# A change to a kernel

A Trainium2 kernel in raw Bass. Each change is traced through the code before it is run; then its result is given, and at the end why.

## The inputs

From the reference program:

~~~python
D_MODEL = 1024
BATCH = 1
SEQ = 256
DEPTH = 1
DEC_BATCH = 1
DEC_SEQ = 1024
PAST_LEN = 512
GRID_W = 64
D_A = D_MODEL
A_GROUPS = 4
A_CHUNK = 128
D_B = D_MODEL
POOL_WINDOWS = (2, 4, 8, 16)
B_GROUPS = len(POOL_WINDOWS)
B_GW = D_B // B_GROUPS
RET_HEADS = 4
RET_DV = D_MODEL // RET_HEADS
RET_DK = RET_DV // 2
RET_CHUNK = 128
PEER_HEADS = 8
PEER_NKEYS = 128
PEER_EXPERTS = PEER_NKEYS * PEER_NKEYS
PEER_DKEY = 256
PEER_TOPK = 16
PEER_BLOCK = 128
N_BRANCH = 3
EPS = 1e-6
IN_SPLITS = (D_A, D_A, D_B, RET_HEADS * RET_DK, RET_HEADS * RET_DK, RET_HEADS * RET_DV,
             RET_HEADS * RET_DV, RET_HEADS * RET_DV, N_BRANCH * D_MODEL)
IN_COLS = sum(IN_SPLITS)
IN_OFFSETS = tuple(int(o) for o in np.cumsum(IN_SPLITS)[:-1])
kernel_name = 'hybrid_gmlp_pool_retention_peer_flow_step'
_drawn_inputs = setup_inputs
def setup_inputs(seed: int = 0) -> dict:
    key = jax.random.key(seed)
    ks = jax.random.split(key, 21)
    f32 = jnp.float32
    nrm = lambda k, shape, s: jax.random.normal(k, shape, f32) * s
    base_logit = jnp.log(2.0 ** (5.0 + jnp.arange(RET_HEADS, dtype=f32)) - 1.0)
    return {
        'x_prompt': nrm(ks[0], (BATCH, SEQ, D_MODEL), 1.0),
        'x_sample': nrm(ks[1], (DEC_BATCH, DEC_SEQ, D_MODEL), 1.0),
        'state_ret': nrm(ks[2], (DEC_BATCH, DEPTH, 2, RET_HEADS, RET_DK, RET_DV), 1.0),
        'c': nrm(ks[3], (DEC_BATCH, D_MODEL), 1.0),
        'c_ctx': nrm(ks[4], (D_MODEL,), 1.0),
        'w_mod': nrm(ks[5], (DEPTH, D_MODEL, 6 * D_MODEL), 0.5 * D_MODEL ** -0.5),
        'b_mod': nrm(ks[6], (DEPTH, 6 * D_MODEL), 0.01),
        'norm_g': 1.0 + nrm(ks[7], (DEPTH, 2, D_MODEL), 0.02),
        'w_in': nrm(ks[8], (DEPTH, D_MODEL, IN_COLS), D_MODEL ** -0.5),
        'w_out': nrm(ks[9], (DEPTH, D_MODEL, D_MODEL), D_MODEL ** -0.5),
        'gmlp_ws': nrm(ks[10], (DEPTH, A_GROUPS, A_CHUNK, A_CHUNK), 0.5 * A_CHUNK ** -0.5),
        'gmlp_b': 1.0 + nrm(ks[11], (DEPTH, A_GROUPS, A_CHUNK), 0.02),
        'gmlp_ln_g': 1.0 + nrm(ks[12], (DEPTH, D_A), 0.02),
        'pool_w': nrm(ks[13], (DEPTH, B_GROUPS, B_GW, B_GW), B_GW ** -0.5),
        'pool_scale': 1.0 + nrm(ks[14], (DEPTH, D_B), 0.02),
        'ret_decay': base_logit[None, None, :] + nrm(ks[15], (DEPTH, 2, RET_HEADS), 0.1),
        'peer_wq': nrm(ks[16], (DEPTH, D_MODEL, PEER_HEADS * PEER_DKEY), D_MODEL ** -0.5),
        'peer_subkeys': nrm(ks[17], (DEPTH, PEER_HEADS, 2, PEER_NKEYS, PEER_DKEY // 2), (PEER_DKEY // 2) ** -0.5),
        'peer_u': nrm(ks[18], (DEPTH, PEER_EXPERTS, D_MODEL), D_MODEL ** -0.5),
        'peer_v': nrm(ks[19], (DEPTH, PEER_EXPERTS, D_MODEL), 0.5),
        'final_norm_g': 1.0 + nrm(ks[20], (D_MODEL,), 0.02),
    }
def setup_inputs(seed=0):
    import zlib
    import numpy as np
    out = dict(_drawn_inputs(seed))
    spreads = {}
    factors = {'gmlp_b': 200.0,
     'gmlp_ln_g': 200.0,
     'pool_scale': 140.678,
     'final_norm_g': 26.975,
     'state_ret': 23.272,
     'peer_wq': 5.366,
     'peer_subkeys': 5.408,
     'peer_u': 6.06,
     'peer_v': 5.387}
    for name, (base, spread) in spreads.items():
        noise = np.random.default_rng([zlib.crc32(name.encode()), seed]).standard_normal(out[name].shape)
        drawn = base * np.exp(spread * noise) if base else spread * noise
        out[name] = __import__('jax').numpy.asarray(drawn.astype(out[name].dtype))
    for name, factor in factors.items():
        out[name] = (out[name] * factor).astype(out[name].dtype)
    return out
~~~

## The kernel

This version passes the check below. Parts that the changes do not touch are left out, as marked.

~~~python
from contextlib import ExitStack, contextmanager
import numpy as np
import concourse.bass as bass
from concourse import mybir
ALU = mybir.AluOpType
ACT = mybir.ActivationFunctionType
AX = mybir.AxisListType
F32 = mybir.dt.float32
U32 = mybir.dt.uint32
ds = bass.ds
P = 128
D = 1024
KD = D // P
CTX = 256
LAT = 1024
T = CTX + LAT
NC = T // P
CC = CTX // P
EPS = 1e-6
GRID_W = 64
WINDOWS = (2, 4, 8, 16)
G = len(WINDOWS)
GW = D // G
HEADS = 4
DK = 128
DV = 256
PH = 8
NK = 128
TOP = 16
SLOTS = 8
UW = 512
LOWEST = -3.0e38
U_MOD, U_A, U_HEAD, U_Z, U_POOL, U_GB, U_OUT = 0, 2, 8, 16, 18, 26, 28
T_HT = 0
T_A = T_HT + 24
T_C = T_A + 60
HEAD_TILES = 26
T_Z = T_C + HEADS * HEAD_TILES
T_POOL = T_Z + 20
T_GB = T_POOL + 20
T_BC = T_GB + 20
T_MT = T_BC + 16
T_END = T_MT + 24
D_MOD = 0
D_LATE = D_MOD + 4
D_MIX = D_LATE + 16
D_PW = D_MIX + 20
D_OUT = D_PW + 20
D_END = D_OUT + 20
TMP_A = 0
TMP_C = TMP_A + 20
TMP_HEAD = 15
TMP_GB = TMP_C + HEADS * TMP_HEAD
LATE_AFTER = (1, 3, 5, 7)
SEGS = ((0, 2, 0), (2, 4, 1), (6, 4, 1))
def box_matrix(n, w):
    a, b = w // 2, w - 1 - w // 2
    at = np.arange(n)
    return ((at[:, None] >= at[None, :] - a) & (at[:, None] <= at[None, :] + b)).astype(np.float64)
def pool_constants():
    rows = LAT // GRID_W
    lat = np.zeros((G, 2, P, LAT // P, UW), np.float32)
    ctx = np.zeros((P, G, CC, CTX), np.float32)
    for g, w in enumerate(WINDOWS):
        r, c = box_matrix(rows, w), box_matrix(GRID_W, w)
        m = np.kron(r / r.sum(0), c / c.sum(0)) - np.eye(LAT)
        lat[g] = m.reshape(LAT // P, P, 2, UW).transpose(2, 1, 0, 3)
        m = box_matrix(CTX, w)
        m = m / m.sum(0) - np.eye(CTX)
        ctx[:, g] = m.reshape(CC, P, CTX).transpose(1, 0, 2)
    return lat.reshape(2 * G, P, KD * UW), ctx.reshape(P, G * CC * CTX)
def pool_sources(g, half):
    w = WINDOWS[g]
    a, b = w // 2, w - 1 - w // 2
    rows = LAT // GRID_W
    first, last = half * rows // 2 - a, (half + 1) * rows // 2 - 1 + b
    return range(max(first, 0) // 2, min(last, rows - 1) // 2 + 1)
class Steps:
    def __init__(self, eng, sem, gate):
        self.eng, self.sem, self.gate, self.base, self.n = eng, sem, gate, 0, 0
    def wait(self, sem, value):
        if isinstance(value, int):
            if value > 0:
                self.eng.wait_ge(sem, value)
        else:
            self.eng.wait_ge(sem, value)
            self.eng.sem_inc(self.gate, 1)
    def step(self, ins):
        self.n += 1
        return ins.then_inc(self.sem, 1)
    def settle(self):
        self.wait(self.sem, self.base + self.n)
    def link(self, ins):
        self.step(ins)
        self.settle()
    @contextmanager
    def loop(self, trips, per_trip):
        base, n = self.base, self.n
        with self.eng.Fori(0, trips) as i:
            if per_trip:
                self.base = base + i * per_trip
            yield i
            assert self.n - n == per_trip, (self.n - n, per_trip)
        self.base, self.n = base, n + per_trip * trips
def build(nc, a):
    with ExitStack() as ctx:
        def sb(name, shape, dt=F32):
            return ctx.enter_context(nc.sbuf_tensor(name, shape, dt))
        def sem(name):
            return ctx.enter_context(nc.semaphore(name))
        HT0, RING0, GC0, A0, R0, AEND = 0, 10240, 18432, 20480, 30720, 43776
        arena = sb("arena", [P, AEND])
        def view(at, n, text=None, **kw):
            v = arena[:, at:at + n]
            return v.rearrange(text, **kw) if text else v
# ... lines 116 to 120 left out
        A = view(A0, NC * D, "p (c d) -> p c d", c=NC)
        Z = view(R0, NC * D, "p (c d) -> p c d", c=NC)
        PT = view(R0 + NC * D, 2 * T, "p (b t) -> p b t", b=2)
# ... lines 124 to 126 left out
        O = view(R0 + 2 * T + NC * DV, NC * 2 * DV, "p (c r d) -> p c r d", c=NC, r=2)
# ... lines 128 to 131 left out
        S = view(r1 + 768, 8 * DV, "p (g r b d) -> p g r b d", g=2, r=2, b=2)
        slots = view(0, SLOTS * 2 * D, "p (s d) -> p s d", s=SLOTS)
        h2 = view(16384, 2 * D, "p (b d) -> p b d", b=2)
        subk = view(GC0, 2 * PH * NK)
        wq = view(A0, KD * 2 * D, "p (k n) -> p k n", k=KD)
        bc = view(A0 + KD * 2 * D, 6 * D, "p (v j d) -> p v j d", v=3, j=2)
# ... lines 138 to 142 left out
        rowbc = sb("rowbc", [P, D])
# ... lines 144 to 155 left out
        xo = tmp[:, 0:2, :].rearrange("p a n -> p (a n)")
        yb = tmp[:, 2:4, :].rearrange("p a n -> p (a n)")
# ... lines 158 to 182 left out
        def early(n):
            early_at[0] += n
            assert early_at[0] <= NC * P
            return late[:, early_at[0] - n:early_at[0]]
# ... lines 187 to 201 left out
        one = sb("one", [P, 12])
        rsum = sb("rsum", [P, 2, PH])
        ps = ctx.enter_context(nc.psum_tensor("ps", [P, 8, 512], F32))
        names = """in_x in_const ring_0 ring_1 mod_0 mod_1 late_in in_gc in_mctx in_pw in_psc in_state in_fg
            in_subk in_wq xo_in state_out y_stored gt2_stored gt2_back y_sum y_sq
            act_full act_emptied dve_full dve_emptied tmp_free
            silu_done mod_done x_squared x_ms x_std x_normed
            ln_var ln_std ln_done pool_consts decay_in lg_exp lg_u lg_ln lg_done exps_done
            mask_done s_init kt_full kd_done sc_full sm_done qd_done o_full o_done kv_full
            state_done o_ms o_std o_ready row_diag merged
            x1_done idx_done row_free dot_done diag_done ls_done exp_done
            gsm_done vacc_full vacc_free y_ms y_std y_done h2_done h2_trans h2T_done h2_sq
            h2_ms h2_std qp_full qp_done qpT_full qpT_done sc2_full sc2_free
            pe_gate act_gate dve_gate pool_gate sp_gate act_step dve_step pool_step""".split()
        s = {n: sem(n) for n in names}
        row_in = [sem(f"row_in_{i}") for i in range(SLOTS)]
        xr_in = [sem(f"xr_in_{i}") for i in range(2)]
        x1_stored = [sem(f"x1_stored_{i}") for i in range(4)]
        x1_in = [sem(f"x1_in_{i}") for i in range(2)]
        ring_in = [s["ring_0"], s["ring_1"]]
        mod_in = [s["mod_0"], s["mod_1"]] + ring_in
        x1d = nc.dram_tensor("x1_scratch", [NC, P, D], F32, kind="Internal").ap()
        gt2d = nc.dram_tensor("gt2_scratch", [P, 2 * D], F32, kind="Internal").ap()
        block = ctx.enter_context(nc.Block())
        def phases(eng_steps, phase, per_pair):
            for p in range(4):
                phase(p, p % 2, p // 2)
            with eng_steps.loop((NC - 6) // 2, per_pair) as m:
                for par in range(2):
                    phase(m * 2 + 4 + par, par, m + 2)
            for p in range(NC - 2, NC + 1):
                phase(p, p % 2, p // 2)
        def does(p):
            if not isinstance(p, int):
                return True, True
            return p < NC, p >= 1
        def hbuf(p, par):
            return rowbc[:, :] if isinstance(p, int) and p == 0 else h2[:, par, :]
        @block.sync
        def _(sp):
            st = Steps(sp, s["sp_gate"], s["sp_gate"])
            def unit(src, slot, used_by, count):
                sp.wait_ge(s[used_by], count)
                sp.dma_start(ring[:, slot].rearrange("p k n -> p (k n)"), src).then_inc(ring_in[slot], 16)
            def mod_unit(n):
                sp.dma_start(mod_slots[n].rearrange("p k n -> p (k n)"), a["wmod"][n]).then_inc(mod_in[n], 16)
# ... lines 248 to 252 left out
            def late(m):
                sp.wait_ge(s["dve_full"], D_LATE + m)
                sp.dma_start(late_mod.rearrange("p k n -> p (k n)"), a["wlate"][m]).then_inc(s["late_in"], 16)
# ... lines 256 to 265 left out
            with sp.Fori(0, HEADS) as h:
# ... lines 267 to 272 left out
                for r in range(2):
                    sp.dma_start(S[:, 1, r, 0, :], a["state"][r, h]).then_inc(s["in_state"], 16)
                sp.wait_ge(s["state_done"], h * (2 * NC) + 2 * CC)
                for r in range(2):
                    sp.dma_start(a["new_state"][r, h], S[:, 0, r, 0, :]).then_inc(s["state_out"], 16)
            sp.wait_ge(s["ln_done"], 1)
            sp.dma_start(rowbc[:, :], a["psc"]).then_inc(s["in_psc"], 16)
            unit(a["wz"][0], 0, "act_full", T_Z - 5)
            unit(a["wz"][1], 1, "act_full", T_Z - 5)
# ... lines 282 to 296 left out
            sp.wait_ge(s["act_emptied"], T_BC + 4)
            sp.dma_start(gt2d, bc[:, 2].rearrange("p j d -> p (j d)")).then_inc(s["gt2_stored"], 16)
            def load_xr(n):
                sp.dma_start(xr[:, n % 2, :], a["x"][n // 2][:, (n % 2) * UW:(n % 2 + 1) * UW]
                             ).then_inc(xr_in[n % 2], 16)
            def store_x1(n):
                sp.wait_ge(s["x1_done"], n + 1)
                sp.dma_start(x1d[n // 2][:, (n % 2) * UW:(n % 2 + 1) * UW],
                             tmp[:, n % 4, :]).then_inc(x1_stored[n % 4], 16)
                if n + 2 < 2 * NC:
                    load_xr(n + 2)
# ... lines 308 to 314 left out
            for n in range(2):
                sp.wait_ge(x1_stored[n], 16)
            sp.dma_start(hbuf(0, 0), x1d[0]).then_inc(x1_in[0], 16)
            for n in range(2, 2 * NC):
                store_x1(n)
            for n in range(4):
                sp.wait_ge(x1_stored[n], 16 * 2 * NC // 4)
            sp.dma_start(bc[:, 2].rearrange("p j d -> p (j d)"), gt2d).then_inc(s["gt2_back"], 16)
            def phase(p, par, k):
                _, rows = does(p)
                if rows:
                    if not isinstance(p, int) or p > 1:
                        sp.wait_ge(s["y_done"], p - 1)
                    sp.dma_start(xo, x1d[p - 1]).then_inc(s["xo_in"], 16)
                if not isinstance(p, int) or p + 1 < NC:
                    if rows:
                        sp.wait_ge(s["dot_done"], p * P)
                    sp.dma_start(h2[:, 1 - par, :], x1d[p + 1]).then_inc(x1_in[1 - par], 16)
                if isinstance(p, int) and p == 1:
                    sp.dma_start(rowbc[:, :], a["fg"]).then_inc(s["in_fg"], 16)
                if rows:
                    sp.wait_ge(s["y_done"], p)
                    sp.dma_start(a["y"][p - 1], yb).then_inc(s["y_stored"], 16)
            phases(st, phase, 0)
            sp.wait_ge(s["y_stored"], 16 * NC)
            sp.wait_ge(s["state_out"], 16 * 2 * HEADS)
        @block.gpsimd
        def _(pool):
            st = Steps(pool, s["pool_step"], s["pool_gate"])
            g = nc.gpsimd
            st.step(g.memset(ident[:, :], 0.0))
            st.step(g.memset(ones[:, :], 1.0))
            st.step(g.memset(zeros[:, :], 0.0))
            st.step(g.iota(relf, [[1, P]], base=0, channel_multiplier=-1,
                           allow_small_or_imprecise_dtypes=True))
            st.step(g.iota(relb, [[-1, P]], base=0, channel_multiplier=1,
                           allow_small_or_imprecise_dtypes=True))
            st.step(g.iota(rowf, [[1, P]], base=1, channel_multiplier=0,
                           allow_small_or_imprecise_dtypes=True))
            st.step(g.iota(rowb, [[-1, P]], base=P, channel_multiplier=0,
                           allow_small_or_imprecise_dtypes=True))
            st.step(g.iota(colf[:, 0:1], [[0, 1]], base=P - 1, channel_multiplier=-1,
                           allow_small_or_imprecise_dtypes=True))
            st.step(g.iota(colf[:, 1:2], [[0, 1]], base=0, channel_multiplier=1,
                           allow_small_or_imprecise_dtypes=True))
            st.step(g.iota(iota16[:, :], [[1, TOP]], base=0, channel_multiplier=0,
                           allow_small_or_imprecise_dtypes=True))
            st.settle()
            st.step(g.affine_select(out=ident[:, :], in_=ident[:, :], compare_op=ALU.not_equal, fill=1.0,
                                    base=0, pattern=[[-1, P]], channel_multiplier=1))
            st.step(g.tensor_scalar(relf, relf, 0.0, None, ALU.max))
            st.step(g.tensor_scalar(relb, relb, 0.0, None, ALU.max))
            st.settle()
            pool.sem_inc(s["pool_consts"], 1)
            pool.wait_ge(s["exps_done"], 1)
            for h in range(HEADS):
                st.step(g.affine_select(out=mask[:, 0, h, :], in_=mask[:, 0, h, :], compare_op=ALU.is_ge,
                                        fill=0.0, base=0, pattern=[[1, P]], channel_multiplier=-1))
                st.step(g.affine_select(out=mask[:, 1, h, :], in_=mask[:, 1, h, :], compare_op=ALU.is_ge,
                                        fill=0.0, base=0, pattern=[[-1, P]], channel_multiplier=1))
            st.settle()
            pool.sem_inc(s["mask_done"], 1)
            pool.wait_ge(s["dve_full"], D_END)
            def phase(p, par, k):
                if not does(p)[1]:
                    return
                st.wait(s["idx_done"], (p - 1) * PH + PH)
                with st.loop(PH // 2, 2) as pair:
                    for odd in range(2):
                        st.link(g.tensor_copy(
                            stage[:, odd, :],
                            idx[:, p - 1, ds(pair * (2 * TOP) + odd * TOP, TOP)]))
                        for j in range(TOP):
                            st.wait(s["row_free"], (p - 1) * P + pair * (2 * TOP) + (odd * TOP + j + 1))
                            g.indirect_dma_start(
                                out=slots[:, j % SLOTS, :], out_offset=None, in_=a["peer"],
                                in_offset=bass.IndirectOffsetOnAxis(ap=stage[:, odd, j:j + 1], axis=0),
                            ).then_inc(row_in[j % SLOTS], 16)
            phases(st, phase, 2 * PH)
        @block.scalar
        def _(eng):
            st = Steps(eng, s["act_step"], s["act_gate"])
            A_ = nc.scalar.activation
# ... lines 398 to 410 left out
            def full(t):
                st.wait(s["act_full"], t + 1)
# ... lines 413 to 449 left out
            def gates(t0, m0, units, func, drain=False):
                for n in range(units * NC):
                    full(t0 + n)
                    if isinstance(m0, int) and m0 + n < 4:
                        pass
                    elif drain and n < 4:
                        st.wait(s["tmp_free"], m0)
                    else:
                        st.wait(s["tmp_free"], m0 + n - 3)
                    bank = (t0 + n) % 4 if isinstance(t0, int) else None
                    A_(tmp[:, n % 4, :], ps[:, bank, :], func).then_inc(s["act_emptied"], 1)
            gates(T_A + 40, TMP_A, 2, ACT.Sigmoid)
            per_scan = NC * 2
            with st.loop(HEADS, 0) as h:
# ... lines 464 to 480 left out
                for it in range(NC):
# ... lines 482 to 488 left out
                    for r in range(2):
# ... lines 490 to 493 left out
                        A_(ps[:, 2 + r, 0:DV], ps[:, 2 + r, 0:DV], ACT.Square,
                           accum_out=ssq[:, 2 * c + r:2 * c + r + 1]).then_inc(s["o_done"], 1)
                st.wait(s["o_ms"], h + 1)
                A_(rms[:, :], rms[:, :], ACT.Sqrt).then_inc(s["o_std"], 1)
                for n in range(15):
                    loc = 11 + n
# ... lines 500 to 502 left out
                    A_(tmp[:, n % 4, :], ps[:, loc % 4, :],
                       ACT.Silu if n < 10 else ACT.Sigmoid).then_inc(s["act_emptied"], 1)
            eng.wait_ge(s["o_ready"], 1)
            eng.wait_ge(s["state_out"], 16 * 2 * HEADS)
# ... lines 507 to 534 left out
                    full(t)
                    A_(hT[:, k, c0 * P:(c0 + cn) * P], ps[:, t % 4, 0:cn * P],
                       ACT.Copy).then_inc(s["act_emptied"], 1)
            eng.sem_inc(s["qp_done"], 1)
            eng.sem_inc(s["qpT_done"], 1)
            eng.wait_ge(s["dve_emptied"], D_OUT)
            def phase(p, par, k):
                prep, rows = does(p)
                if prep:
                    st.wait(x1_in[par], (k + 1) * 16)
                    st.wait(s["h2_done"], p)
                    for half in range(2):
                        A_(ps[:, 6 + half, :], hbuf(p, par)[:, half * UW:(half + 1) * UW], ACT.Square,
                           accum_out=one[:, half:half + 1]).then_inc(s["h2_sq"], 1)
                    st.wait(s["h2_ms"], p + 1)
                    A_(one[:, 3:4], one[:, 2:3], ACT.Sqrt).then_inc(s["h2_std"], 1)
                    for half in range(2):
                        st.wait(s["h2_trans"], p * 2 + (half + 1))
                        A_(h2T[:, 4 * half:4 * half + 4, :],
                           ps[:, 6 + half, :].rearrange("p (k t) -> p k t", k=4),
                           ACT.Copy).then_inc(s["h2T_done"], 1)
                if rows:
                    st.wait(s["gsm_done"], p)
                def weights(hd, j0, j1):
                    for j in range(j0, j1):
                        n = (p - 1) * P + hd * TOP + j
                        st.wait(s["dot_done"], n + 1)
                        st.link(A_(gelu16[:, j:j + 1], dot16[:, j:j + 1], ACT.Gelu_apprx_tanh))
                        st.link(A_(wgt16[:, j:j + 1], gelu16[:, j:j + 1], ACT.Copy,
                                   scale=gsm[:, ds(hd * TOP + j, 1)]))
                        st.wait(s["row_free"], n + 1)
                        A_(diag[:, j % SLOTS, :], ident[:, :], ACT.Copy,
                           scale=wgt16[:, j:j + 1]).then_inc(s["diag_done"], 1)
                with st.loop(PH, 2 * TOP * rows) as hd:
                    if rows:
                        weights(hd, 0, 2)
                    if prep:
                        st.wait(s["qp_full"], p * PH + hd + 1)
                        A_(qp, ps[:, 2, 0:256], ACT.Copy).then_inc(s["qp_done"], 1)
                    if rows:
                        weights(hd, 2, 4)
                    if prep:
                        st.wait(s["qpT_full"], p * PH + hd + 1)
                        A_(qpT.rearrange("p s t -> p (s t)"), ps[:, 3, 0:256],
                           ACT.Copy).then_inc(s["qpT_done"], 1)
                    if rows:
                        weights(hd, 4, TOP)
                if prep:
                    st.wait(s["ls_done"], p + 1)
                    A_(expd, expd, ACT.Exp).then_inc(s["exp_done"], 1)
                if rows:
                    st.wait(s["y_sum"], p)
                    A_(xo, yb, ACT.Square, accum_out=one[:, 4:5]).then_inc(s["y_sq"], 1)
                    st.wait(s["y_ms"], p)
                    A_(one[:, 7:8], one[:, 6:7], ACT.Sqrt).then_inc(s["y_std"], 1)
            phases(st, phase, 2 * PH * 2 * TOP)
        @block.tensor
        def _(pe):
            st = Steps(pe, s["pe_gate"], s["pe_gate"])
            mm = nc.tensor.matmul
            def group(out, pairs):
                for n, (lhs, rhs) in enumerate(pairs):
                    last = mm(out, lhs, rhs, start=n == 0, stop=n == len(pairs) - 1)
                return last
            def unit_in(slot, pair):
                st.wait(ring_in[slot], (pair + 1) * 16)
            def act_tile(t, n=None, drain=False):
                if isinstance(t, int) and t < 4:
                    return
                st.wait(s["act_emptied"], t if drain else t - 3)
            def dve_tile(t):
                if isinstance(t, int) and t < 4:
                    return
                st.wait(s["dve_emptied"], t - 3)
            def transposed(src, t0):
                for k in range(KD):
                    for n, (c0, cn, _) in enumerate(SEGS):
                        t = t0 + 3 * k + n
                        act_tile(t)
                        for c in range(cn):
                            last = nc.tensor.transpose(ps[:, t % 4, c * P:(c + 1) * P],
                                                       src[:, c0 + c, k * P:(k + 1) * P], ident[:, :])
                        last.then_inc(s["act_full"], 1)
            def project(t0, pair, drain=False, late=None):
                for slot in range(2):
                    unit_in(slot, pair)
# ... lines 621 to 770 left out
            def out_chunk(c):
                for j in range(2):
                    n = 2 * c + j
                    if n >= 2:
                        st.wait(s["dve_emptied"], D_OUT + n - 1)
                    group(ps[:, j, :], [(hT[:, k, c * P:(c + 1) * P], ring[:, j, k, :])
                                        for k in range(KD)]).then_inc(s["dve_full"], 1)
# ... lines 778 to 781 left out
            pe.sem_inc(s["row_free"], SLOTS)
# ... lines 783 to 801 left out
                def sum_rows(hd, j0, j1):
                    for j in range(j0, j1):
                        st.wait(s["diag_done"], (p - 1) * P + hd * TOP + (j + 1))
                        for half in range(2):
                            last = mm(ps[:, half, :], diag[:, j % SLOTS, :],
                                      slots[:, j % SLOTS, D + half * UW:D + (half + 1) * UW],
                                      start=False, stop=False)
                        last.then_inc(s["row_free"], 1)
                def head(hd, odd):
                    n = p * PH + hd
                    if prep:
                        st.wait(s["qp_done"], n + 1)
                        group(ps[:, 2, 0:256], [(h2T[:, k, :], wq[:, k, ds(hd * 256, 256)])
                                                for k in range(KD)]).then_inc(s["qp_full"], 1)
                    if rows:
                        sum_rows(hd, 0, 2)
                    else:
                        out_chunk(CC + hd)
                    if prep:
                        st.wait(s["qp_done"], n + 2)
                        st.wait(s["qpT_done"], n + 1)
                        for side in range(2):
                            last = nc.tensor.transpose(ps[:, 3, side * P:(side + 1) * P],
                                                       qp[:, side * P:(side + 1) * P], ident[:, :])
                        last.then_inc(s["qpT_full"], 1)
                    if rows:
                        sum_rows(hd, 2, 4)
                    if prep:
                        st.wait(s["qpT_done"], n + 2)
                        st.wait(s["sc2_free"], n + 1)
                        for side in range(2):
                            last = mm(ps[:, 4 + odd, side * NK:(side + 1) * NK], qpT[:, side, :],
                                      subk[:, ds(hd * 256 + side * NK, NK)], start=True, stop=True)
                        last.then_inc(s["sc2_full"], 1)
                    if rows:
                        sum_rows(hd, 4, TOP)
# ... lines 838 to 850 left out
        def _(dve):
            st = Steps(dve, s["dve_step"], s["dve_gate"])
            v = nc.vector
            def full(t):
                st.wait(s["dve_full"], t + 1)
# ... lines 856 to 865 left out
            def mod_columns(t, at, blocks):
                full(t)
                v.tensor_tensor(mod[:, at:at + blocks, :],
                                ps[:, 4 + t % 4, 0:2 * blocks].rearrange("p (b j) -> p b j", b=blocks),
                                bmod[:, at:at + blocks].unsqueeze(2).to_broadcast([P, blocks, 2]),
                                ALU.add).then_inc(s["dve_emptied"], 1)
            def scaled_norm(n):
                st.link(v.scalar_tensor_tensor(
                    out=s12[:, n], in0=mod[:, 8 + 24 * n:16 + 24 * n, :], scalar=1.0,
                    in1=ng[:, 8 * n:8 * n + 8].unsqueeze(2).to_broadcast([P, KD, 2]),
                    op0=ALU.add, op1=ALU.mult))
            def late_columns(m):
                mod_columns(D_LATE + m, 16 + 2 * m, 2)
# ... lines 879 to 1017 left out
            for n in range(20):
# ... lines 1019 to 1021 left out
                st.link(v.tensor_tensor(gate, gate, Z[:, c, j * UW:(j + 1) * UW], ALU.mult))
                v.tensor_tensor(dst, dst, gate, ALU.add).then_inc(s["tmp_free"], 1)
            dve.wait_ge(s["tmp_free"], TMP_GB + 20)
            dve.sem_inc(s["merged"], 1)
            for n in range(16):
# ... lines 1027 to 1032 left out
                v.tensor_tensor(tmp[:, n % 4, :].rearrange("p (b n) -> p b n", b=4),
                                ident[:, :].unsqueeze(1).to_broadcast([P, 4, P]),
                                src.unsqueeze(2).to_broadcast([P, 4, P]),
                                ALU.mult).then_inc(s["row_diag"], 1)
            dve.wait_ge(s["act_emptied"], T_END)
            def x1_tile(n):
                c, j = n // 2, n % 2
                full(D_OUT + n)
                if n >= 4:
                    dve.wait_ge(x1_stored[n % 4], 16 * (n // 4))
                slot = tmp[:, n % 4, :]
                v.tensor_tensor(slot, ps[:, j, :], bc[:, 2, 0 if c < CC else 1, j * UW:(j + 1) * UW],
                                ALU.mult).then_inc(s["dve_emptied"], 1)
                dve.wait_ge(s["dve_emptied"], D_OUT + n + 1)
                dve.wait_ge(xr_in[n % 2], 16 * (n // 2 + 1))
                v.tensor_tensor(slot, slot, xr[:, n % 2, :], ALU.add).then_inc(s["x1_done"], 1)
            for n in range(2 * CC):
                x1_tile(n)
            dve.sem_inc(s["sc2_free"], 2)
            def top16(values, spare, out_v, out_i):
                st.link(v.max(out_v[:, 0:8], values))
                st.step(v.max_index(out_i[:, 0:8], out_v[:, 0:8], values))
                st.link(v.match_replace(spare, out_v[:, 0:8], values, LOWEST))
                st.link(v.max(out_v[:, 8:16], spare))
                st.link(v.max_index(out_i[:, 8:16], out_v[:, 8:16], spare))
            def dots_of(p, par, hd, j0, j1):
                last_h2 = rowbc[:, :] if isinstance(p, int) and p == 1 else h2[:, 1 - par, :]
                for j in range(j0, j1):
                    st.wait(row_in[j % SLOTS], ((p - 1) * (P // SLOTS) + hd * 2 + (j // SLOTS + 1)) * 16)
                    row = slots[:, j % SLOTS, 0:D]
                    v.tensor_tensor_reduce(out=row, in0=row, in1=last_h2, scale=1.0, scalar=0.0,
                                           op0=ALU.mult, op1=ALU.add,
                                           accum_out=dot16[:, j:j + 1]).then_inc(s["dot_done"], 1)
            def side_top(p, hd, odd, side):
                st.wait(s["sc2_full"], p * PH + hd + 1)
                top16(ps[:, 4 + odd, side * NK:(side + 1) * NK], rest, tv[:, side, :], ti[:, side, :])
                if side:
                    dve.sem_inc(s["sc2_free"], 1)
            def square_top(hd):
                st.step(v.tensor_copy(tf[:, :, :], ti[:, :, :]))
                st.link(v.tensor_tensor(cand, tv[:, 0, :].unsqueeze(2).to_broadcast([P, TOP, TOP]),
                                        tv[:, 1, :].unsqueeze(1).to_broadcast([P, TOP, TOP]), ALU.add))
                flat = cand.rearrange("p a b -> p (a b)")
                top16(flat, cand2, bv[:, :], bp[:, :])
                st.step(v.tensor_copy(logit[:, ds(hd * TOP, TOP)], bv[:, :]))
            def expert_numbers(p, hd):
                st.step(v.tensor_scalar(ab[:, 0, :], bp[:, :], 4, None, ALU.logical_shift_right))
                st.link(v.tensor_scalar(ab[:, 1, :], bp[:, :], 15, None, ALU.bitwise_and))
                st.link(v.tensor_copy(abf[:, :, :], ab[:, :, :]))
                st.link(v.tensor_tensor(hot, abf[:, :, :].unsqueeze(3).to_broadcast([P, 2, TOP, TOP]),
                                        iota16[:, :].unsqueeze(1).unsqueeze(1).to_broadcast(
                                            [P, 2, TOP, TOP]), ALU.is_equal))
                st.link(v.tensor_tensor(hot, hot, tf[:, :, :].unsqueeze(2).to_broadcast([P, 2, TOP, TOP]),
                                        ALU.mult))
                st.link(v.tensor_reduce(picked[:, :, :], hot, AX.X, ALU.add))
                v.scalar_tensor_tensor(out=idx[:, p, ds(hd * TOP, TOP)], in0=picked[:, 0, :],
                                       scalar=float(NK), in1=picked[:, 1, :], op0=ALU.mult,
                                       op1=ALU.add).then_inc(s["idx_done"], 1)
                st.wait(s["idx_done"], p * PH + hd + 1)
            def phase(p, par, k):
                prep, rows = does(p)
                j = 1 if not isinstance(p, int) else (0 if p < CC else 1)
                if prep:
                    st.wait(s["h2_sq"], p * 2 + 2)
                    st.link(v.tensor_tensor(one[:, 8:9], one[:, 0:1], one[:, 1:2], ALU.add))
                    v.tensor_scalar(one[:, 2:3], one[:, 8:9], 1.0 / D, EPS, ALU.mult,
                                    ALU.add).then_inc(s["h2_ms"], 1)
                    st.wait(s["h2_std"], p + 1)
                    st.link(v.reciprocal(one[:, 9:10], one[:, 3:4]))
                    hb = hbuf(p, par)
                    st.link(v.scalar_tensor_tensor(out=hb, in0=hb,
                                                   scalar=one[:, 9:10], in1=bc[:, 0, j, :],
                                                   op0=ALU.mult, op1=ALU.mult))
                    v.tensor_tensor(hb, hb, bc[:, 1, j, :],
                                    ALU.add).then_inc(s["h2_done"], 1)
                    st.wait(s["h2_done"], p + 1)
                if not rows:
                    for hd in range(PH):
                        for n in (2 * (CC + hd), 2 * (CC + hd) + 1):
                            x1_tile(n)
                        for side in range(2):
                            side_top(p, hd, hd % 2, side)
                        square_top(hd)
                        expert_numbers(p, hd)
                else:
                    with st.loop(PH // 2, 2 * HEAD_PREP * prep) as pair:
                        for odd in range(2):
                            hd = pair * 2 + odd
                            dots_of(p, par, hd, 0, 5)
                            for side in range(2):
                                if prep:
                                    side_top(p, hd, odd, side)
                                dots_of(p, par, hd, 5 + 2 * side, 7 + 2 * side)
                            if prep:
                                square_top(hd)
                            dots_of(p, par, hd, 9, 11)
                            if prep:
                                expert_numbers(p, hd)
                            dots_of(p, par, hd, 11, TOP)
                if prep:
                    lv = logit.rearrange("p (h k) -> p h k", h=PH)
                    ev = expd.rearrange("p (h k) -> p h k", h=PH)
                    v.tensor_tensor(ev, lv, lv[:, :, 0:1].to_broadcast([P, PH, TOP]),
                                    ALU.subtract).then_inc(s["ls_done"], 1)
                    st.wait(s["exp_done"], p + 1)
                    st.link(v.tensor_reduce(rsum[:, 0, :], ev, AX.X, ALU.add))
                    st.link(v.reciprocal(rsum[:, 1, :], rsum[:, 0, :]))
                    if rows:
                        st.wait(s["diag_done"], p * P)
                    v.tensor_tensor(gsm.rearrange("p (h k) -> p h k", h=PH), ev,
                                    rsum[:, 1, :].unsqueeze(2).to_broadcast([P, PH, TOP]),
                                    ALU.mult).then_inc(s["gsm_done"], 1)
                if rows:
                    jo = 1 if not isinstance(p, int) else (0 if p - 1 < CC else 1)
                    st.wait(s["gt2_back"], 16)
                    st.wait(s["y_stored"], (p - 1) * 16)
                    st.wait(s["vacc_full"], p)
                    st.link(v.tensor_tensor(yb, ps[:, 0:2, :].rearrange("p b n -> p (b n)"),
                                            bc[:, 2, jo, :], ALU.mult))
                    dve.sem_inc(s["vacc_free"], 1)
                    st.wait(s["xo_in"], p * 16)
                    st.link(v.tensor_tensor(yb, yb, xo, ALU.add))
                    dve.sem_inc(s["y_sum"], 1)
                    st.wait(s["y_sq"], p)
                    v.tensor_scalar(one[:, 6:7], one[:, 4:5], 1.0 / D, EPS, ALU.mult,
                                    ALU.add).then_inc(s["y_ms"], 1)
                    st.wait(s["y_std"], p)
                    st.wait(s["in_fg"], 16)
                    st.link(v.reciprocal(one[:, 5:6], one[:, 7:8]))
                    v.scalar_tensor_tensor(out=yb, in0=yb, scalar=one[:, 5:6], in1=rowbc[:, :],
                                           op0=ALU.mult, op1=ALU.mult).then_inc(s["y_done"], 1)
                    st.wait(s["y_done"], p)
            HEAD_PREP = 3 * 5 + 2 + 1 + 2 + 1 + 3
            per_phase = 3 + PH * HEAD_PREP + 2 + 2 + 1
            phases(st, phase, 2 * per_phase)
def scan_chunk(it, r):
    if it < CC:
        return it if r == 0 else CC - 1 - it
    return it if r == 0 else NC - 1 + CC - it
def units_of(w):
    n = w.shape[1] // UW
    return np.ascontiguousarray(w.reshape(KD, P, n, UW).transpose(2, 1, 0, 3)).reshape(n, P, KD * UW)
def columns_of(x):
    x = x.reshape(-1, x.shape[-1] // P, P)
    return np.ascontiguousarray(x.transpose(2, 0, 1)).reshape(P, -1)
def spread(x):
    return np.ascontiguousarray(np.broadcast_to(x.reshape(1, -1), (P, x.size)))
def kernel(x_prompt, x_sample, state_ret, c, c_ctx, w_mod, b_mod, norm_g, w_in, w_out,
# ... lines 1181 to 1230 left out
    for name, value in host.items():
        host[name] = np.ascontiguousarray(value)
        a[name] = nc.dram_tensor(f"in_{name}", value.shape, F32, kind="ExternalInput").ap()
    a["y"] = nc.dram_tensor("out_y", [NC, P, D], F32, kind="ExternalOutput").ap()
    a["new_state"] = nc.dram_tensor("out_state", [2, HEADS, DK, DV], F32, kind="ExternalOutput").ap()
# ... lines 1236 to 1242 left out
~~~

## The check

Each version is built for the chip and then run in the instruction-level simulator with its race detector on. The run must end, and the outputs must be finite and agree with the reference within bounds. A version can fail by a data race, a semaphore race, a deadlock, NaN or inf, wrong values, a read of memory that it has not written, or a refusal by the build. The simulator fills memory that was never written with NaN and refuses most reads of bytes that still belong to an earlier tile.

## Change 1, to the kernel above

~~~diff
--- before.py
+++ after.py
@@ -209,7 +209,7 @@
             ln_var ln_std ln_done pool_consts decay_in lg_exp lg_u lg_ln lg_done exps_done
             mask_done s_init kt_full kd_done sc_full sm_done qd_done o_full o_done kv_full
             state_done o_ms o_std o_ready row_diag merged
-            x1_done idx_done row_free dot_done diag_done ls_done exp_done
+            x1_done xn_in idx_done row_free dot_done diag_done ls_done exp_done
             gsm_done vacc_full vacc_free y_ms y_std y_done h2_done h2_trans h2T_done h2_sq
             h2_ms h2_std qp_full qp_done qpT_full qpT_done sc2_full sc2_free
             pe_gate act_gate dve_gate pool_gate sp_gate act_step dve_step pool_step""".split()
@@ -237,6 +237,8 @@
             return p < NC, p >= 1
         def hbuf(p, par):
             return rowbc[:, :] if isinstance(p, int) and p == 0 else h2[:, par, :]
+        def x1_place(p, par):
+            return hbuf(p, par) if isinstance(p, int) and p < 2 else yb
         @block.sync
         def _(sp):
             st = Steps(sp, s["sp_gate"], s["sp_gate"])
@@ -322,20 +324,23 @@
             sp.dma_start(bc[:, 2].rearrange("p j d -> p (j d)"), gt2d).then_inc(s["gt2_back"], 16)
             def phase(p, par, k):
                 _, rows = does(p)
+                if not isinstance(p, int) or p > 1:
+                    sp.wait_ge(s["y_done"], p - 1)
+                    sp.dma_start(a["y"][p - 2], yb).then_inc(s["y_stored"], 16)
                 if rows:
+                    sp.dma_start(xo, x1d[p - 1]).then_inc(s["xo_in"], 16)
+                if isinstance(p, int) and p == 0:
+                    sp.dma_start(hbuf(1, 1), x1d[1]).then_inc(x1_in[1], 16)
+                elif not isinstance(p, int) or p + 1 < NC:
                     if not isinstance(p, int) or p > 1:
-                        sp.wait_ge(s["y_done"], p - 1)
-                    sp.dma_start(xo, x1d[p - 1]).then_inc(s["xo_in"], 16)
-                if not isinstance(p, int) or p + 1 < NC:
-                    if rows:
-                        sp.wait_ge(s["dot_done"], p * P)
-                    sp.dma_start(h2[:, 1 - par, :], x1d[p + 1]).then_inc(x1_in[1 - par], 16)
+                        sp.wait_ge(s["y_stored"], (p - 1) * 16)
+                    sp.dma_start(yb, x1d[p + 1]).then_inc(s["xn_in"], 16)
                 if isinstance(p, int) and p == 1:
+                    sp.wait_ge(s["dot_done"], P)
                     sp.dma_start(rowbc[:, :], a["fg"]).then_inc(s["in_fg"], 16)
-                if rows:
-                    sp.wait_ge(s["y_done"], p)
-                    sp.dma_start(a["y"][p - 1], yb).then_inc(s["y_stored"], 16)
             phases(st, phase, 0)
+            sp.wait_ge(s["y_done"], NC)
+            sp.dma_start(a["y"][NC - 1], yb).then_inc(s["y_stored"], 16)
             sp.wait_ge(s["y_stored"], 16 * NC)
             sp.wait_ge(s["state_out"], 16 * 2 * HEADS)
         @block.gpsimd
@@ -538,16 +543,27 @@
             eng.sem_inc(s["qp_done"], 1)
             eng.sem_inc(s["qpT_done"], 1)
             eng.wait_ge(s["dve_emptied"], D_OUT)
+            def stats(q, par):
+                if isinstance(q, int) and q < 2:
+                    st.wait(x1_in[q], 16)
+                else:
+                    st.wait(s["xn_in"], (q - 1) * 16)
+                st.wait(s["h2_done"], q)
+                for half in range(2):
+                    A_(ps[:, 6 + half, :], x1_place(q, par)[:, half * UW:(half + 1) * UW], ACT.Square,
+                       accum_out=one[:, half:half + 1]).then_inc(s["h2_sq"], 1)
+                st.wait(s["h2_ms"], q + 1)
+                A_(one[:, 3:4], one[:, 2:3], ACT.Sqrt).then_inc(s["h2_std"], 1)
+            def finish_y(n):
+                st.wait(s["y_sum"], n)
+                A_(xo, yb, ACT.Square, accum_out=one[:, 4:5]).then_inc(s["y_sq"], 1)
+                st.wait(s["y_ms"], n)
+                A_(one[:, 7:8], one[:, 6:7], ACT.Sqrt).then_inc(s["y_std"], 1)
             def phase(p, par, k):
                 prep, rows = does(p)
+                if isinstance(p, int) and p == 0:
+                    stats(0, 0)
                 if prep:
-                    st.wait(x1_in[par], (k + 1) * 16)
-                    st.wait(s["h2_done"], p)
-                    for half in range(2):
-                        A_(ps[:, 6 + half, :], hbuf(p, par)[:, half * UW:(half + 1) * UW], ACT.Square,
-                           accum_out=one[:, half:half + 1]).then_inc(s["h2_sq"], 1)
-                    st.wait(s["h2_ms"], p + 1)
-                    A_(one[:, 3:4], one[:, 2:3], ACT.Sqrt).then_inc(s["h2_std"], 1)
                     for half in range(2):
                         st.wait(s["h2_trans"], p * 2 + (half + 1))
                         A_(h2T[:, 4 * half:4 * half + 4, :],
@@ -565,7 +581,7 @@
                         st.wait(s["row_free"], n + 1)
                         A_(diag[:, j % SLOTS, :], ident[:, :], ACT.Copy,
                            scale=wgt16[:, j:j + 1]).then_inc(s["diag_done"], 1)
-                with st.loop(PH, 2 * TOP * rows) as hd:
+                def head(hd):
                     if rows:
                         weights(hd, 0, 2)
                     if prep:
@@ -579,15 +595,19 @@
                            ACT.Copy).then_inc(s["qpT_done"], 1)
                     if rows:
                         weights(hd, 4, TOP)
+                head(0)
+                if not isinstance(p, int) or p > 1:
+                    finish_y(p - 1)
+                head(1)
+                if not isinstance(p, int) or p + 1 < NC:
+                    stats(p + 1, 1 - par)
+                with st.loop(PH - 2, 2 * TOP * rows) as others:
+                    head(others + 2)
                 if prep:
                     st.wait(s["ls_done"], p + 1)
                     A_(expd, expd, ACT.Exp).then_inc(s["exp_done"], 1)
-                if rows:
-                    st.wait(s["y_sum"], p)
-                    A_(xo, yb, ACT.Square, accum_out=one[:, 4:5]).then_inc(s["y_sq"], 1)
-                    st.wait(s["y_ms"], p)
-                    A_(one[:, 7:8], one[:, 6:7], ACT.Sqrt).then_inc(s["y_std"], 1)
             phases(st, phase, 2 * PH * 2 * TOP)
+            finish_y(NC)
         @block.tensor
         def _(pe):
             st = Steps(pe, s["pe_gate"], s["pe_gate"])
@@ -1089,23 +1109,50 @@
                                        scalar=float(NK), in1=picked[:, 1, :], op0=ALU.mult,
                                        op1=ALU.add).then_inc(s["idx_done"], 1)
                 st.wait(s["idx_done"], p * PH + hd + 1)
+            def stats(q):
+                st.wait(s["h2_sq"], q * 2 + 2)
+                st.link(v.tensor_tensor(one[:, 8:9], one[:, 0:1], one[:, 1:2], ALU.add))
+                v.tensor_scalar(one[:, 2:3], one[:, 8:9], 1.0 / D, EPS, ALU.mult,
+                                ALU.add).then_inc(s["h2_ms"], 1)
+                st.wait(s["h2_std"], q + 1)
+                st.link(v.reciprocal(one[:, 9:10], one[:, 3:4]))
+            def normalise(q, par):
+                j = 1 if not isinstance(q, int) else (0 if q < CC else 1)
+                hb = hbuf(q, par)
+                st.link(v.scalar_tensor_tensor(out=hb, in0=x1_place(q, par), scalar=one[:, 9:10],
+                                               in1=bc[:, 0, j, :], op0=ALU.mult, op1=ALU.mult))
+                v.tensor_tensor(hb, hb, bc[:, 1, j, :], ALU.add).then_inc(s["h2_done"], 1)
+            def finish_y(n):
+                st.wait(s["xo_in"], n * 16)
+                st.link(v.tensor_tensor(yb, yb, xo, ALU.add))
+                dve.sem_inc(s["y_sum"], 1)
+                st.wait(s["y_sq"], n)
+                v.tensor_scalar(one[:, 6:7], one[:, 4:5], 1.0 / D, EPS, ALU.mult,
+                                ALU.add).then_inc(s["y_ms"], 1)
+                st.wait(s["y_std"], n)
+                st.wait(s["in_fg"], 16)
+                st.link(v.reciprocal(one[:, 5:6], one[:, 7:8]))
+                v.scalar_tensor_tensor(out=yb, in0=yb, scalar=one[:, 5:6], in1=rowbc[:, :],
+                                       op0=ALU.mult, op1=ALU.mult).then_inc(s["y_done"], 1)
+                st.wait(s["y_done"], n)
             def phase(p, par, k):
                 prep, rows = does(p)
-                j = 1 if not isinstance(p, int) else (0 if p < CC else 1)
-                if prep:
-                    st.wait(s["h2_sq"], p * 2 + 2)
-                    st.link(v.tensor_tensor(one[:, 8:9], one[:, 0:1], one[:, 1:2], ALU.add))
-                    v.tensor_scalar(one[:, 2:3], one[:, 8:9], 1.0 / D, EPS, ALU.mult,
-                                    ALU.add).then_inc(s["h2_ms"], 1)
-                    st.wait(s["h2_std"], p + 1)
-                    st.link(v.reciprocal(one[:, 9:10], one[:, 3:4]))
-                    hb = hbuf(p, par)
-                    st.link(v.scalar_tensor_tensor(out=hb, in0=hb,
-                                                   scalar=one[:, 9:10], in1=bc[:, 0, j, :],
-                                                   op0=ALU.mult, op1=ALU.mult))
-                    v.tensor_tensor(hb, hb, bc[:, 1, j, :],
-                                    ALU.add).then_inc(s["h2_done"], 1)
-                    st.wait(s["h2_done"], p + 1)
+                ahead = not isinstance(p, int) or p + 1 < NC
+                if not rows:
+                    stats(0)
+                    normalise(0, 0)
+                def head(hd, odd):
+                    dots_of(p, par, hd, 0, 5)
+                    for side in range(2):
+                        if prep:
+                            side_top(p, hd, odd, side)
+                        dots_of(p, par, hd, 5 + 2 * side, 7 + 2 * side)
+                    if prep:
+                        square_top(hd)
+                    dots_of(p, par, hd, 9, 11)
+                    if prep:
+                        expert_numbers(p, hd)
+                    dots_of(p, par, hd, 11, TOP)
                 if not rows:
                     for hd in range(PH):
                         for n in (2 * (CC + hd), 2 * (CC + hd) + 1):
@@ -1114,21 +1161,22 @@
                             side_top(p, hd, hd % 2, side)
                         square_top(hd)
                         expert_numbers(p, hd)
+                        if hd == 1:
+                            stats(1)
                 else:
-                    with st.loop(PH // 2, 2 * HEAD_PREP * prep) as pair:
+                    head(0, 0)
+                    if not isinstance(p, int) or p > 1:
+                        finish_y(p - 1)
+                    head(1, 1)
+                    if ahead:
+                        stats(p + 1)
+                    with st.loop(PH // 2 - 1, 2 * HEAD_PREP * prep) as pair:
                         for odd in range(2):
-                            hd = pair * 2 + odd
-                            dots_of(p, par, hd, 0, 5)
-                            for side in range(2):
-                                if prep:
-                                    side_top(p, hd, odd, side)
-                                dots_of(p, par, hd, 5 + 2 * side, 7 + 2 * side)
-                            if prep:
-                                square_top(hd)
-                            dots_of(p, par, hd, 9, 11)
-                            if prep:
-                                expert_numbers(p, hd)
-                            dots_of(p, par, hd, 11, TOP)
+                            head(pair * 2 + (2 + odd), odd)
+                if ahead:
+                    if rows:
+                        st.wait(s["dot_done"], p * P)
+                    normalise(p + 1, 1 - par)
                 if prep:
                     lv = logit.rearrange("p (h k) -> p h k", h=PH)
                     ev = expd.rearrange("p (h k) -> p h k", h=PH)
@@ -1150,21 +1198,10 @@
                     st.link(v.tensor_tensor(yb, ps[:, 0:2, :].rearrange("p b n -> p (b n)"),
                                             bc[:, 2, jo, :], ALU.mult))
                     dve.sem_inc(s["vacc_free"], 1)
-                    st.wait(s["xo_in"], p * 16)
-                    st.link(v.tensor_tensor(yb, yb, xo, ALU.add))
-                    dve.sem_inc(s["y_sum"], 1)
-                    st.wait(s["y_sq"], p)
-                    v.tensor_scalar(one[:, 6:7], one[:, 4:5], 1.0 / D, EPS, ALU.mult,
-                                    ALU.add).then_inc(s["y_ms"], 1)
-                    st.wait(s["y_std"], p)
-                    st.wait(s["in_fg"], 16)
-                    st.link(v.reciprocal(one[:, 5:6], one[:, 7:8]))
-                    v.scalar_tensor_tensor(out=yb, in0=yb, scalar=one[:, 5:6], in1=rowbc[:, :],
-                                           op0=ALU.mult, op1=ALU.mult).then_inc(s["y_done"], 1)
-                    st.wait(s["y_done"], p)
             HEAD_PREP = 3 * 5 + 2 + 1 + 2 + 1 + 3
             per_phase = 3 + PH * HEAD_PREP + 2 + 2 + 1
             phases(st, phase, 2 * per_phase)
+            finish_y(NC)
 def scan_chunk(it, r):
     if it < CC:
         return it if r == 0 else CC - 1 - it
~~~

### Trace

1. The diff, hunk by hunk.
- Names: adds semaphore `xn_in`.
- `x1_place(p, par)`: `hbuf` for int p below 2, otherwise `yb` (tmp slots 2 and 3).
- SP `phase`: the store of y moves one phase later, `xo` is loaded each phase with rows, chunk 1 still loads straight into `hbuf(1, 1)` in phase 0, and later chunks load into `yb` with `xn_in`. The wait on `dot_done` stays only before the `fg` load. The last y store comes after the phases.
- ACT: `stats(q)` and `finish_y(n)` are split out. Heads 0 and 1 are peeled, with `finish_y(p-1)` after head 0 and `stats(p+1)` after head 1. `finish_y(NC)` comes at the end.
- DVE: `stats`, `normalise` and `finish_y` mirror this. Phase 0 gains `if hd == 1: stats(1)`, `normalise(p+1)` comes after the heads, and `finish_y(NC)` comes last.

2. SP counts on `y_stored`. Phase 2 waits `y_done` 1, stores y[0] (count 16), then waits `y_stored` 16 before loading x1d[3] into `yb`. Phase 5 waits `y_done` 4, stores y[3] (count 64) and waits 64. Phase 9 stores y[7] (128) and loads nothing ahead. Phase 10 stores y[8] (144). After the phases y[9] gives 160, which is `16 * NC`. DVE writes `yb` from PSUM in phase p after waiting `(p - 1) * 16`, the same count. The counts agree.

3. Does `xn_in` match? Phase 1 gives 16 and `stats(2)` waits `(q - 1) * 16` = 16. Phase 5 gives 80 and `stats(6)` waits 80. Phase 8 gives 128 and `stats(9)` waits 128. One load is outstanding at a time, because the next needs `y_done`. This closes.

4. Can the `xo` load land on live data? It holds x1d[n-1] for `finish_y(n)`, and ACT's Square then overwrites it. SP in phase p waits `y_done` p-1 before reloading, and `y_done` follows `y_std`, which follows the Square on ACT. `xo_in` reaches n*16 for `finish_y(n)`. Closed by `sp.wait_ge(s["y_done"], p - 1)`.

5. Banks 6 and 7 and the columns of `one`. ACT's `stats(p+1)` writes banks 6 and 7 after its own h2T copies of phase p and after `qp_full` of heads 0 and 1. It also waits `h2_done` at q = p+1, which `normalise(p)` gives. Column 9 is written by `stats` and read by `normalise`, while `finish_y` uses only columns 4 to 7. No overlap shows. The PE's transposing lines are left out (partly left out: phase).

6. Is h2 overwritten too soon? `normalise(p+1, 1 - par)` writes `h2[:, 1 - par]`, which the dots of phase p read. It is preceded by `st.wait(s["dot_done"], p * P)`. For p = 1 the dots read `rowbc`, and the `fg` load waits `dot_done` P. Closed.

7. Builder counts. On DVE a steady phase takes 2 links in `stats`, 1 in `normalise`, 8 heads, 2 for `rsum`, 1 for the PSUM product and 2 in `finish_y`, which matches `per_phase` = 3 + heads + 5. The inner loop carries 3 trips of two heads, plus two peeled. On ACT 2 peeled heads and 6 looped ones of 32 steps give 256 a phase. The loop assertions hold.

8. Phase 0 is the unusual one: who supplies `stats(1)`? On DVE, the x1 tiles before it are 0 to 3 from `for n in range(2 * CC)`. Head 0 does tiles 4 and 5, head 1 does 6 and 7. Then `if hd == 1: stats(1)` runs `st.wait(s["h2_sq"], q * 2 + 2)`, which is 4. At this point `x1_done` can be at most 8.

9. `h2_sq` 3 and 4 come only from ACT's `stats(1)`, after its head 1. That begins with `st.wait(x1_in[q], 16)` for q = 1. Who raises `x1_in[1]`? SP in phase 0: `sp.dma_start(hbuf(1, 1), x1d[1]).then_inc(x1_in[1], 16)`. The load issued earlier, `sp.dma_start(hbuf(0, 0), x1d[0])`, raises `x1_in[0]` only.

10. When does SP reach its phase 0? Before it, in unchanged code, comes `for n in range(2, 2 * NC): store_x1(n)`, and each call does `sp.wait_ge(s["x1_done"], n + 1)`. After that come the waits on all four `x1_stored` at 80 and the gt2 reload. With `x1_done` at 8, n = 2 to 7 pass and n = 8 waits for 9. Tile 8 is `2 * (CC + hd)` at hd = 2, which DVE executes only after `stats(1)`.

11. Could a left-out line break the cycle? Lines 308 to 314 precede the wait for the first two x1 tiles. In the passing kernel phase 1 waited `x1_in[1]` at 16 with the phase 0 load as its supplier, and a further increment in those lines would let that wait pass before the phase 0 load landed. The printed lines give no other supplier. The cycle is DVE (`h2_sq` 4) on ACT (`x1_in[1]`) on SP (`x1_done` 9) on DVE.

12. Did the old code have this edge? There the first use of `x1_in[1]` was at ACT's phase 1, after DVE had run all eight heads and all 20 tiles. The move to head 1 of phase 0 creates the dependence.

13. Does anything go wrong earlier? `normalise(0, 0)` drops the trailing wait on `h2_done`, but no DVE instruction before the stall reads `rowbc` again. `stats(0)` uses `x1_in[0]` 16, supplied once tiles 0 and 1 are stored. Nothing fails first.

14. Weighing: the later-phase handoffs close by their waits, but phase 0 has a three-engine cycle independent of timing. The run is forecast to stop with DVE at `h2_sq` 4, ACT at `x1_in[1]` 16 and SP at `x1_done` 9; PE and GpSimd then starve behind them.

Verdict before the run: it deadlocks (chance of passing: 3 in 100).

### Result

The version deadlocked.

~~~text
DeadlockException: Deadlock detected!
simulate(): machine quiescent with 8 timeline(s) still parked — deadlock:
  Core 0: ACT waits for SP, SP waits for DVE, DVE waits for ACT.
  The program has branches, so an instruction said to be still to come may never run.
  Core 0: ACT is stuck at I-3402 (EventSemaphore, just before kernel.py:553): x1_in_1 (Sem208) is 0 and must be >= 16. SP I-279 (DMACopy, kernel.py:333) would add 16, but comes 25 instructions after I-241, where SP is stuck.
  Core 0: SP is stuck at I-241 (DMACopy, kernel.py:306): x1_done (Sem159) is 8 and must be >= 9. DVE I-16252 (TensorTensor, kernel.py:1068) would add 1, but comes 6 instructions after I-16241, where DVE is stuck; 11 more instructions would add to it.
  Core 0: DVE is stuck at I-16241 (TensorTensor, kernel.py:1114): h2_sq (Sem176) is 2 and must be >= 4. ACT I-3403 (Activation, kernel.py:553) would add 1, but comes 1 instruction after I-3402, where ACT is stuck; 13 more instructions would add to it.
  Core 0: PL is stuck at I-394 (EventSemaphore, just after kernel.py:378): dve_full (Sem124) is 70 and must be >= 80. PE I-11915 (Matmult, kernel.py:617) would add 1, but comes 21 instructions after I-11891, where PE is stuck; 9 more instructions would add to it.
  Core 0: PE is stuck at I-11891 (EventSemaphore, just before kernel.py:844): qp_done (Sem180) is 3 and must be >= 4. ACT I-3416 (Activation, kernel.py:589) would add 1, but comes 8 instructions after I-3402, where ACT is stuck; 21 more instructions would add to it.
~~~

## Trying a fix

Steps 8 to 12 found this cycle: `h2_sq` 2 of 4, `x1_in_1` 0 of 16, `x1_done` 8 of 9. An earlier load would hit ring slot 1, which `h2[:, 1, :]` overlaps and `out_chunk` still reads, so both `stats(1)` calls must follow head 7.

~~~diff
--- before.py
+++ after.py
@@ -600,8 +600,10 @@
                     finish_y(p - 1)
                 head(1)
-                if not isinstance(p, int) or p + 1 < NC:
+                if not isinstance(p, int) or 0 < p < NC - 1:
                     stats(p + 1, 1 - par)
                 with st.loop(PH - 2, 2 * TOP * rows) as others:
                     head(others + 2)
+                if isinstance(p, int) and p == 0:
+                    stats(1, 1)
                 if prep:
                     st.wait(s["ls_done"], p + 1)
@@ -1162,5 +1164,5 @@
                         square_top(hd)
                         expert_numbers(p, hd)
-                        if hd == 1:
+                        if hd == PH - 1:
                             stats(1)
                 else:
~~~

By head 7 all 20 x1 tiles are computed, so SP can pass its stores and load chunk 1 while ACT and DVE wait. Both engines then run `stats(1)` before `ls_done`, in the same order. The move lies outside the repeated phases, so their step totals stay. The main risk is a race in the later use of `yb`, `xo` or banks 6 and 7 that the stall hid; the printed waits appear to cover these, but some PE lines are left out. Chance of passing: 87 in 100.

The patched version passed the check.

The run confirms that the cycle is gone and that the later phases finish without a reported race; it was not run on a chip. The patch cures the fault. It gives up, in phase 0 alone, the overlap of `stats(1)` with heads 2 to 7. "must follow head 7" is too strong: `out_chunk(CC + hd)` for the last head comes after a wait for only head 6's `qp_done`, so the two calls need only let x1 tile 19 be computed first. ACT's call could stand before its head 7 only if DVE's stood between `x1_tile(19)` and head 7's `side_top`. Moving ACT's call alone would make a new cycle, because ACT would wait for `h2_ms` 2 while DVE waited for head 7's `sc2_full`, which needs ACT's head 7. The overlap with ring slot 1 rests on the left-out `ring` view, likely from `RING0` and `GC0`.

## Why change 1 failed

An engine's blocked wait holds back all its later instructions, so a wait must not stand ahead of work that its own supplier needs. The rule comes from the code, where each queue issues in order. Before the change, chunk 1's statistics stood in phase 1, behind every x1 tile. A chip would hang too: the Trainium skill's page on debugging hangs names unsatisfiable semaphore waits as a cause.

The trace in hindsight. The forecast of a deadlock was right, and steps 8 to 10 decided it.

Step 11 left open whether the left-out SP lines raise `x1_in[1]`. The message settles that: the count had stayed at zero, with the phase 0 DMA as the pending supplier. Step 5 did not close the use of banks 6 and 7 against the left-out PE lines. The deadlock says nothing about it, but the patched version, with steady phases unchanged, passed the check. Step 14 also foresaw PE and GpSimd parked behind the cycle.

To carry over. When a wait is moved earlier, find the instruction that supplies it, here a DMA. Check that every wait ahead of that supplier on its queue can be met without any instruction that is held back, directly or through other engines, by the moved wait. Check a peeled first phase on its own, since its suppliers can stand behind other work than those of the steady phases.
